# A change to a kernel

A Trainium2 kernel in raw Bass. Each change is traced through the code before it is run; then its result is given, and at the end why.

## The inputs

From the reference program:

~~~python
D_MODEL = 1024
BATCH = 1
SEQ = 512
DEPTH = 2
N_CONV_LAYERS = DEPTH // 2
N_ATTN_LAYERS = DEPTH - N_CONV_LAYERS
CONV_WIDTH = 3
HEAD_DIM = 64
N_HEADS = D_MODEL // HEAD_DIM
BRANCHES = ((128, 1), (512, 4), (2048, 16))
N_BRANCHES = len(BRANCHES)
Q_WIDTH = N_BRANCHES * N_HEADS * HEAD_DIM
D_FF = -(-8 * D_MODEL // (3 * 256)) * 256
ROPE_THETA = 10000.0
RMS_EPS = 1e-6
NEG_INF = -1e30
DEPTH_2 = 1
D_MIX = D_MODEL
N_Q_HEADS = 8
N_KV_HEADS = 2
Q_PER_KV = N_Q_HEADS // N_KV_HEADS
D_ATTN = N_Q_HEADS * HEAD_DIM
D_CONV = D_MIX - D_ATTN
CONV_WIDTH_2 = 31
WINDOW = 128
BLOCK = 128
N_BUCKETS = 32
MAX_EXACT = N_BUCKETS // 2
MAX_DISTANCE = 128
D_FF_2 = int(math.ceil(8 * D_MODEL / 3 / 256) * 256)
EPS = 1e-6
D_Q = N_Q_HEADS * HEAD_DIM
D_KV = N_KV_HEADS * HEAD_DIM
D_IN = D_Q + 2 * D_KV + 2 * D_CONV
_drawn_inputs = setup_inputs
def setup_inputs(seed=0):
    out = dict(first_inputs(seed))
    for name, value in second_inputs(seed + 1).items():
        if name != "x":
            out[name + "_2"] = value
    return out
def setup_inputs(seed=0):
    import zlib
    import numpy as np
    out = dict(_drawn_inputs(seed))
    spreads = {}
    factors = {'ffn_post_g_2': 3.055, 'conv_dw_b_2': 3.68, 'conv_ln_b_2': 7.568, 'attn_sinks_2': 8.0}
    for name, (base, spread) in spreads.items():
        noise = np.random.default_rng([zlib.crc32(name.encode()), seed]).standard_normal(out[name].shape)
        drawn = base * np.exp(spread * noise) if base else spread * noise
        out[name] = __import__('jax').numpy.asarray(drawn.astype(out[name].dtype))
    for name, factor in factors.items():
        out[name] = (out[name] * factor).astype(out[name].dtype)
    return out
~~~

## The kernel

This version passes the check below. Parts that the changes do not touch are left out, as marked.

~~~python
import itertools
import math
from contextlib import ExitStack
import numpy as np
import concourse.bass as bass
from concourse import mybir
F32 = mybir.dt.float32
F32R = mybir.dt.float32r
BF16 = mybir.dt.bfloat16
I32 = mybir.dt.int32
ACT = mybir.ActivationFunctionType
ALU = mybir.AluOpType
AX = mybir.AxisListType
P = 128
S = 512
D = 1024
KC = D // P
D_FF = 2816
FC = D_FF // P
HD = 64
# ... lines 21 to 27 left out
PE_BLOCK = CB - 1
# ... lines 29 to 32 left out
GROUP = 9
# ... lines 34 to 42 left out
QKV = DOWN_A + FC // 2
# ... lines 44 to 67 left out
CDB = CDW + TAPS2 * CB
LNG = CDB + CB
# ... lines 70 to 72 left out
POST_GAIN = [None, G_MIX_POST, G_FFN_POST, G_MIX_POST + KC, G_FFN_POST + KC, G2_MIX_POST, G2_FFN_POST]
# ... lines 74 to 100 left out
class SelfOrder:
    def __init__(self, eng, sem):
        self.eng, self.sem, self.n, self.i, self.per = eng, sem, 0, None, 0
    def mark(self, ins):
        ins.then_inc(self.sem, 1)
        self.n += 1
# ... lines 107 to 109 left out
    def wait(self, back=0):
        self.eng.wait_ge(self.sem, self.value(back))
    def link(self, ins):
        self.mark(ins)
        self.wait()
# ... lines 115 to 127 left out
GROUP_STEPS = [(pair, names) for pair in range(2) for names in PAIR_STEPS]
def interleaved(units, chunks):
    done = 0
    for n, (pair, names) in enumerate(GROUP_STEPS):
        for name in names:
            yield "step", pair, name
# ... lines 134 to 152 left out
def program(nc, x_t, pos, w_all, par, par2, masks, ident_c, zr_c, rel, onehot, skew, out_t):
    ctx = ExitStack()
    with ctx:
# ... lines 156 to 163 left out
        def sem(name):
            return ctx.enter_context(nc.semaphore(name))
# ... lines 166 to 194 left out
        v1s = [sb(f"v1s{b}", [P, 4, 2, 3 * HD], at=v_at + b * 4 * 2 * 3 * HD * 4) for b in range(3)]
# ... lines 196 to 213 left out
        ident = sb("ident", [P, P])
# ... lines 215 to 219 left out
        st = sb("st", [P, 96])
        ACC, TMP, RQ = 0, 3, 5
        p0 = sb("p0", [P, 2, 4, 256], at=work_at)
        pq = sb("pq", [P, 2, 256], at=4 * S * 4 + work_at)
        pt = sb("pt", [P, 2, 256], at=5 * S * 4 + work_at)
        r_pre_p = r_pre[:].rearrange("p (a k) -> p a k", a=2)
        def p_slot(it, a):
            return p0[:, a, it, :] if it < 4 else pq[:, a, :] if it % 2 == 0 else r_pre_p[:, a, :]
        ln_l = sb("ln_l", [P, 2, S], at=work_at)
# ... lines 229 to 234 stand in the diff
        PADDED = TAPS2 - 1 + S
        u_hi = sb("u_hi", [P, PADDED], F32R, at=region + K16 + 4 * S * 4)
        u_lo = sb("u_lo", [P, PADDED], F32R, at=region + 2 * K16 + 4 * S * 4)
        rel_s = sb("rel_s", [P, 8], at=region)
        onehot_s = sb("onehot_s", [P, 384], at=region + 64)
        erow = sb("erow", [P, 384], at=region + 2048)
        pos_i = sb("pos_i", [P, S], I32, at=region + 4096)
# ... lines 242 to 244 left out
        bank = [ctx.enter_context(nc.psum_tensor(f"bank{i}", [P, S], F32)) for i in range(8)]
# ... lines 246 to 302 left out
        at_exp = sem("at_exp")
        at_perm = sem("at_perm")
        at_diff = sem("at_diff")
        at_c0 = sem("at_c0")
        at_cm = sem("at_cm")
        at_scaled = sem("at_scaled")
        at_trans = sem("at_trans")
        at_ptcopy = sem("at_ptcopy")
        at_av = sem("at_av")
# ... lines 312 to 317 stand in the diff
        b_scores = sem("b_scores")
        b_logits = sem("b_logits")
        b_negmax = sem("b_negmax")
        b_exp = sem("b_exp")
        b_prob = sem("b_prob")
        b_trans = sem("b_trans")
        b_ptcopy = sem("b_ptcopy")
# ... lines 325 to 354 left out
        PRE_GAIN = [G_MIX_PRE, G_FFN_PRE, None, G_FFN_PRE + KC, G2_MIX_PRE, G2_FFN_PRE]
        def parts_of(u):
            if not QKV <= u < ATT_OUT:
                return [(slice(0, UNIT), None)]
            lam = (u - QKV) % GROUP
            col = G_MIX_PRE + KC if lam < 6 and lam % 2 == 0 else G_KV
            if lam < 7:
                return [(slice(256 * k, 256 * k + 256), gain(col + k)) for k in range(KC)]
            half = KC // 2
            return [(slice(512 * k, 512 * k + 512), gain(col + half * (lam - 7) + k)) for k in range(half)]
        def gain(col):
            return par_s[:, col:col + 1]
        def pair_count(group, pair, per, n):
            return per * (2 * group + pair) + n
# ... lines 369 to 372 left out
        def piece(n):
            return slice(256 * PIECES[n][0], 256 * PIECES[n][1])
        @block.sync
        def _(sp):
# ... lines 377 to 383 left out
            sp.dma_start(ident[:], ident_c).then_inc(tables_loaded, 16)
            sp.dma_start(zr[:], zr_c).then_inc(tables_loaded, 16)
            sp.dma_start(mask_f[:], masks).then_inc(tables_loaded, 16)
            sp.dma_start(pos_i[:], pos.to_broadcast([P, S])).then_inc(tables_loaded, 16)
# ... lines 388 to 399 left out
        def _(pool):
# ... lines 401 to 403 left out
            for n in range(8):
                pool.wait_ge(unit_done, CONV_IN + 4 + n)
                pool.dma_start(skew[n:n + 1], erow[n:n + 1, :].unsqueeze(1).to_broadcast([1, P, 384])).then_inc(skew_written, 16)
# ... lines 407 to 414 left out
        def _(act):
# ... lines 416 to 428 left out
            def round_parts(u, parts, last):
                for part, g in parts:
                    ins = nc.scalar.activation(w_hi[slot(u)][:, part], w_raw[u % 2][:, part], ACT.Copy,
                                               scale=1.0 if g is None else g)
# ... lines 433 to 439 left out
            def rstd(stat, out, width, ready):
                order.link(nc.scalar.activation(out, stat, ACT.Ln, bias=eps_t[:], scale=1.0 / width))
                nc.scalar.activation(out, out, ACT.Exp, scale=-0.5).then_inc(ready, 1)
# ... lines 443 to 469 left out
            def pre_norm_hi(t, m, c=slice(0, S)):
                scale = 1.0 if PRE_GAIN[t] is None else gain(PRE_GAIN[t] + m)
                nc.scalar.activation(x_hi[:, m, c], h[:, m, c], ACT.Copy, scale=scale).then_inc(xhi_done, 1)
# ... lines 473 to 491 left out
            def ffn(u0, ev, n, sil):
                def pair(l, i=None, first=False):
# ... lines 494 to 498 left out
                    for m in range(2):
                        act.wait_ge(fff_ready, run(i, 4, sil + l + m + 1))
                        c = l + m if i is None else 4 * i + (l + m)
                        nc.scalar.activation(ff_hi[:, c, :], work[:, 4 + m, :], ACT.Copy).then_inc(ffhi_done, 1)
# ... lines 503 to 505 left out
                pair(0, first=True)
                with act.Fori(0, (FC - 2) // 4) as i:
                    pair(2, i)
                    pair(4, i)
# ... lines 510 to 526 left out
            for n, (first, last) in enumerate(PIECES):
                act.wait_ge(first_landed[n], 16 if n == 0 else 32)
                for p in range(2):
# ... lines 530 to 534 left out
                    ins = nc.scalar.activation(w_hi[p][:, piece(n)], w_raw[p][:, piece(n)], ACT.Copy)
# ... lines 536 to 546 left out
            for l in range(12):
# ... lines 548 to 552 left out
                if l % 3 == 2:
                    for m in range(2):
                        b = 2 * (l // 3) + m
                        act.wait_ge(mixf_ready, b + 1)
                        nc.scalar.activation(mix_hi[:, b, :], cg[:, m, :], ACT.Copy).then_inc(mixhi_done, 1)
# ... lines 558 to 569 left out
            pre_norm(2)
            def attend(group, pair, name):
                def cnt(per, n):
                    return pair_count(group, pair, per, n)
                if name[0] == "S":
                    for it, a in itertools.product(SCORED[name], range(2)):
                        act.wait_ge(at_negmax, cnt(16, 2 * it + a + 1))
# ... lines 577 to 595 stand in the diff
                    for j in range(4):
                        at = 64 * (j % 2) + 32 * half
                        act.dma_start(qk[at:at + 32, j // 2::2, :],
                                      qk_next[32 * j:32 * j + 32, half::2, :]).then_inc(qk_moved, 16)
            for lam in range(2, GROUP - 2):
                round_unit(QKV + lam + 2)
            move_qk(0)
# ... lines 603 to 613 left out
            def mix_hi_block(b):
                act.wait_ge(at_out, 2 * b + 3)
                nc.scalar.activation(mix_hi[:, b, :], o_t[:, b, :], ACT.Copy).then_inc(mixhi_done, 1)
# ... lines 617 to 621 left out
            for n, (pair, names) in enumerate(GROUP_STEPS):
                for name in names:
                    attend(3, pair, name)
# ... lines 625 to 631 left out
                if fill and fill[0] == 0 and fill[2]:
# ... lines 633 to 637 left out
                    nc.scalar.activation(part[:, m, :], bank[2 + m % 2][:], ACT.Copy).then_inc(fill_saved, 1)
# ... lines 639 to 651 left out
            for l in range(7):
# ... lines 653 to 658 left out
                if l == 4:
                    act.wait_ge(gated, 1)
                    nc.scalar.activation(u_hi[:], u2[:, PE_BLOCK, 0:PADDED],
                                         ACT.Copy).then_inc(uhi_done, 1)
                    nc.scalar.preload_act_table_set("natural_log_exp_and_others")
            def exponentials(t):
# ... lines 665 to 667 left out
                for hh in range(8):
                    nc.scalar.activation(x[:, hh, lo:256], x[:, hh, lo:256], ACT.Exp, scale=-1.0,
                                         bias=nm2s[t % 2][:, hh:hh + 1],
                                         accum_out=l2s[t % 2][:, hh:hh + 1]).then_inc(b_exp, 1)
                nc.scalar.activation(es2s[t % 2], es2s[t % 2], ACT.Exp).then_inc(b_exp, 1)
            def tile_hi(t):
                act.wait_ge(b_av, t + 1)
                nc.scalar.activation(mix_hi[:, 0:4, t * P:(t + 1) * P],
                                     bank[6][:].rearrange("p (b c) -> p b c", b=4),
                                     ACT.Copy).then_inc(mixhi_done, 1)
            act.wait_ge(v_turned, 1)
            nc.scalar.activation(v2[:].rearrange("p t c -> p (t c)"), bank[4][:], ACT.Copy).then_inc(v2_ready, 1)
            exponentials(0)
            for t in range(4):
# ... lines 682 to 684 left out
                for hh in range(DVE_HEADS[t], 8):
                    act.wait_ge(b_exp, 9 * t + hh + 1)
                    nc.scalar.activation(x[:, hh, lo:256], x[:, hh, lo:256], ACT.Copy,
                                         scale=rl2[:, hh:hh + 1]).then_inc(b_prob, 1)
                if t:
                    act.wait_ge(b_av, t)
                for n in range(4):
                    if n == 2 and t in (1, 2):
# ... lines 693 to 695 left out
                        round_parts(OUT2A, [(slice(UNIT // 2 * (t - 1), UNIT // 2 * t), None)], t == 2)
                    elif n == 2 and t == 3:
                        act.wait_ge(unit_done, DIAG2 + 2)
                        nc.scalar.activation(c2[:, PE_BLOCK, :], bank[7][:], ACT.Identity,
                                             bias=par2_s[:, CDB + PE_BLOCK:CDB + PE_BLOCK + 1]).then_inc(pe_conv_taken, 1)
# ... lines 701 to 703 left out
                    nc.scalar.activation(dst, bank[4 + n % 2][:].rearrange("p (h k) -> p h k", h=2)[:, :, lo:256],
                                         ACT.Copy).then_inc(b_ptcopy, 1)
# ... lines 706 to 709 left out
            def save_part(n):
                act.wait_ge(part_done, n + 1)
                nc.scalar.activation(y[:, 4 + n, :], bank[2 + n % 2][:], ACT.Copy).then_inc(part_saved, 1)
# ... lines 713 to 723 left out
            for b in range(CB):
                act.wait_ge(ln_scaled, b + 1)
                nc.scalar.activation(c2[:, b, :], c2[:, b, :], ACT.Silu, bias=par2_s[:, LNB + b:LNB + b + 1],
                                     scale=par2_s[:, LNG + b:LNG + b + 1]).then_inc(z_done, 1)
                act.wait_ge(z_done, b + 1)
                nc.scalar.activation(x_hi[:, b, :], c2[:, b, :], ACT.Copy).then_inc(zhi_done, 1)
            nc.scalar.preload_act_table_set("natural_log_exp_and_others")
            round_unit(OUT2B)
            for m in range(4):
# ... lines 733 to 736 left out
                nc.scalar.activation(mix_hi[:, 4 + m, :], bank[m][:], ACT.Copy).then_inc(mixhi_done, 1)
# ... lines 738 to 756 left out
            def end_copy(hf, m):
                c = slice(0, S) if m == 0 else HALVES[hf]
                nc.scalar.activation(y[:, m, c], bank[m][:, c], ACT.Copy,
                                     scale=gain(POST_GAIN[6] + m)).then_inc(end_copied, 1)
# ... lines 761 to 776 left out
        def _(dve):
# ... lines 778 to 809 left out
            def xadd_pair(t, n):
# ... lines 811 to 813 left out
                v.tensor_tensor(sq[:, 0:2, :], sq[:, 0:2, :], sq[:, 2 * n:2 * n + 2, :], ALU.add).then_inc(xacc_done, 1)
            def xadd_last(t):
                dve.wait_ge(xacc_done, 4 * t + 3)
                v.tensor_tensor(sq[:, 0, :], sq[:, 0, :], sq[:, 1, :], ALU.add).then_inc(xacc_done, 1)
# ... lines 818 to 822 left out
            def yadd(t, i):
# ... lines 824 to 826 left out
                v.tensor_tensor(work[:, ACC, :], work[:, ACC, :], work[:, 1 + (i - 1) % 2, :],
                                ALU.add).then_inc(yacc_done, 1)
# ... lines 829 to 831 left out
            def post_norm(t):
# ... lines 833 to 844 left out
                for i, m in enumerate(Y_ORDER[t]):
                    if m not in IN_PSUM[t]:
                        y_ready(t, i)
                        if t == 5:
                            dve.wait_ge(part_saved, m - 3)
                            v.tensor_tensor(y[:, m, :], y[:, m, :], bank[OUT2_BANK[m]][:], ALU.add).then_inc(y_copied, 1)
# ... lines 851 to 862 left out
            def post_norm_summed():
                def block_sum(m):
                    y_ready(3, m)
                    v.tensor_tensor(y[:, m, :], part[:, m, :], bank[m][:], ALU.add).then_inc(y_copied, 1)
                def squares_sum(a, b, c=slice(0, S)):
                    dve.wait_ge(ysq_done, squared_count(3, max(a, b)))
                    v.tensor_tensor(y_sq[:, a, c], y_sq[:, a, c], y_sq[:, b, c], ALU.add).then_inc(yacc_done, 1)
# ... lines 870 to 878 left out
            def residual(t, m, c=slice(0, S)):
# ... lines 880 to 883 left out
                v.tensor_tensor(h[:, m, c], h[:, m, c], work[:, TMP + m % 2, c], ALU.add).then_inc(h_ready, 1)
# ... lines 885 to 907 left out
            def ffn(u0, ev, t, sil):
                def pair(l, i=None, first=False):
# ... lines 910 to 921 left out
                    v.tensor_tensor(work[:, 4, :], work[:, 4, :], work[:, 2, :], ALU.mult).then_inc(fff_ready, 1)
                    dve.wait_ge(evac, run(i, 4, ev + l + 2))
                    v.tensor_tensor(work[:, 5, :], work[:, 5, :], work[:, 3, :], ALU.mult).then_inc(fff_ready, 1)
# ... lines 925 to 969 left out
            v.tensor_scalar(erow[0:8, :], bank[2][0:8, 0:384], HD ** 0.5, None, ALU.mult).then_inc(b_rowcopied, 1)
# ... lines 971 to 973 left out
            v.tensor_copy(ident_b[:], ident[:]).then_inc(casts_ready, 1)
# ... lines 975 to 988 left out
            for l in range(12):
# ... lines 990 to 1023 left out
                else:
# ... lines 1025 to 1034 left out
                    for m in range(2):
                        v.tensor_tensor(cg[:, m, :], cg[:, m, :], cv[:, m, :], ALU.mult).then_inc(mixf_ready, 1)
# ... lines 1037 to 1052 left out
            v.tensor_tensor(cos_t[:], cos_t[:], r_pre[:], ALU.mult)
            order.mark(v.tensor_tensor(sin_t[:], sin_t[:], r_pre[:], ALU.mult))
            order.wait()
            v.memset(cm, 0.0).then_inc(at_out, 1)
            def rotate_first(lam, b, group):
                f = 1.0 if lam % 2 else HD ** -0.5
                if group or lam:
                    dve.wait_ge(rope_done, 6 * group + lam)
                v.scalar_tensor_tensor(turned[:, 0, :], b[0][:], f, cos_t[:], ALU.mult, ALU.mult)
                return v.scalar_tensor_tensor(turned[:, 3, :], b[0][:], f, sin_t[:], ALU.mult, ALU.mult)
            def rotate_second(lam, b, group):
                br, is_k = lam // 2, lam % 2
                f = 1.0 if is_k else HD ** -0.5
                dst = [qk_next[:, 4 * br + 2 * is_k + n, :] for n in range(2)]
                if br:
                    dst = [d.rearrange("p (r n) -> p n r", r=4) for d in dst]
                def seen(slot):
                    t_ = turned[:, slot, :]
                    return t_.rearrange("p (n r) -> p n r", r=4) if br else t_
                v.scalar_tensor_tensor(turned[:, 1, :], b[1][:], f, sin_t[:], ALU.mult, ALU.mult)
                v.scalar_tensor_tensor(turned[:, 2, :], b[1][:], f, cos_t[:], ALU.mult, ALU.mult).then_inc(evac, 1)
                dve.wait_ge(evac, EV_QKV + EV_GROUP * group + lam + 1)
                v.tensor_tensor(dst[0], seen(0), seen(1), ALU.subtract)
                v.tensor_tensor(dst[1], seen(2), seen(3), ALU.add).then_inc(rope_done, 1)
            def take_v(br, t, src):
                src = src.rearrange("p (a c d) -> p a c d", a=2, c=2)
                col = r_col[:, (4 if br == 0 else 0) + t:(4 if br == 0 else 0) + t + 1]
                dst = v1s[br][:, t, :, :].rearrange("p a (c d) -> p a c d", c=3)[:, :, 0:3:2, :]
                return v.tensor_scalar(dst, src, col, None, ALU.mult)
# ... lines 1082 to 1085 left out
            def take_v12(t):
                for br in (1, 2):
                    ins = take_v(br, t, V12_BANKS[t][:, (br - 1) * 256:br * 256])
# ... lines 1089 to 1093 left out
            def attend(group, pair, name):
                def cnt(per, n):
                    return pair_count(group, pair, per, n)
                if name[0] == "S":
                    if name == "S0":
                        dve.wait_ge(at_out, cnt(2, 1))
                    for it, a in itertools.product(SCORED[name], range(2)):
# ... lines 1101 to 1103 left out
                        dve.wait_ge(at_scores, cnt(8, 2 * (it // 2) + a + 1))
                        if it >= 6:
                            dve.wait_ge(at_trans, cnt(16, 2 * (it - 6) + a + 1))
                        v.tensor_tensor_reduce(p_slot(it, a)[:, lo:256], scores_of(it, a, lo),
                                               mask_b[:, m0:m0 + 256 - lo], -1.0,
                                               -NEG if it < 4 else nm0r[:, n:n + 1], ALU.add, ALU.min,
                                               (nm0 if it < 4 else nm)[:, n:n + 1]).then_inc(at_negmax, 1)
                    if pair == 0 and name == "S1":
                        take_v12(3)
                    if name == "S7":
                        dve.wait_ge(at_negmax, cnt(16, 16))
                        v.tensor_tensor(cdiff, nm, nm0r, ALU.subtract).then_inc(at_diff, 1)
                elif name == "MAXPERM":
                    dve.wait_ge(at_perm, cnt(2, 1))
                    order.link(v.tensor_copy(nm0r, bank[4][:, 0:8]))
                elif name[0] == "T":
# ... lines 1120 to 1122 left out
                    for a in range(2):
                        dve.wait_ge(at_trans, cnt(16, 2 * k + a + 1))
                        if k:
                            dve.wait_ge(at_av, cnt(16, 2 * (k - 1) + a + 1))
                        if it < 4:
# ... lines 1128 to 1130 left out
                            if c == 1:
                                v.tensor_copy(dst[:, 0], src[:, 0]).then_inc(at_ptcopy, 1)
                            else:
                                v.tensor_copy(dst, src).then_inc(at_ptcopy, 1)
                        else:
                            v.tensor_copy(pt[:, a, :], bank[4 + a][:, 0:256]).then_inc(at_ptcopy, 1)
                elif name == "FACTOR":
                    dve.wait_ge(at_c0, cnt(1, 1))
                    for j in range(4):
                        rows = slice(32 * j, 32 * j + 32)
                        dst = cm[rows, :].rearrange("p (r j a) -> p r j a", r=4, j=4)[:, :, j, :]
                        ins = v.tensor_copy(dst, c0[rows, :].rearrange("p (r a) -> p r a", r=4))
                    ins.then_inc(at_cm, 1)
# ... lines 1144 to 1149 stand in the diff
                            dve.wait_ge(at_exp, cnt(16, 2 * t + a + 1))
# ... lines 1151 to 1163 stand in the diff
                    dve.wait_ge(unit_done, QKV + lam + 1)
                if lam < 6:
                    rotate_first(lam, banks_of(lam), 0)
                    rotate_second(lam, banks_of(lam), 0)
                elif lam == 6:
                    v.tensor_copy(r_col[:], bank[2][:, 0:8]).then_inc(rcol_ready, 1)
# ... lines 1170 to 1178 stand in the diff
                    rest_unit(QKV + GROUP)
            for g in range(1, 4):
                u0 = QKV + GROUP * g
                if g > 1:
                    rest_unit(u0)
                take_v12_banks(g - 1)
                dve.wait_ge(unit_done, u0)
# ... lines 1186 to 1216 left out
            for n, (pair, names) in enumerate(GROUP_STEPS):
                if n == 31:
                    dve.wait_ge(at_av, 16 * KC)
                    dve.wait_ge(w_rounded, FFN_B + 2)
                    rest_parts(FFN_B + 1, quarters(FFN_B + 1)[0:2], False)
                for name in names:
                    attend(3, pair, name)
# ... lines 1224 to 1243 left out
                if FILL_B <= n < FILL_B + KC and n != 25:
                    for m in (5, 6) if n == 26 else (n - FILL_B,):
# ... lines 1246 to 1250 left out
                        v.tensor_tensor(part[:, m, :], part[:, m, :], bank[2 + m % 2][:],
                                        ALU.add).then_inc(fill_added, 1)
# ... lines 1253 to 1261 left out
            order.mark(v.tensor_scalar(nsink, par2_s[:, SINK:SINK + 8], -1.0, None, ALU.mult))
# ... lines 1263 to 1270 left out
            for pair in zip(first, beside):
                taps += pair
            for pair in zip(second[6:], third[15:]):
                taps += pair
# ... lines 1275 to 1285 left out
            def conv_signal():
                order.wait()
                v.tensor_copy(st[:, 64:65], st[:, 0:1]).then_inc(conv_ready, 1)
# ... lines 1289 to 1328 left out
            def logits(t):
# ... lines 1330 to 1338 left out
                v.tensor_tensor(es2s[t % 2], par2_s[:, SINK:SINK + 8], nm2, ALU.add).then_inc(b_negmax, 1)
# ... lines 1340 to 1347 left out
            for t in range(4):
# ... lines 1349 to 1354 left out
                v.reciprocal(rl2, l2s[t % 2]).then_inc(rl2_ready, 1)
                dve.wait_ge(rl2_ready, t + 1)
                for hh in range(DVE_HEADS[t]):
                    v.tensor_scalar(x[:, hh, lo:256], x[:, hh, lo:256], rl2[:, hh:hh + 1], None,
                                    ALU.mult).then_inc(b_prob_dve, 1)
# ... lines 1360 to 1374 left out
            for b in range(CB):
                v.scalar_tensor_tensor(c2[:, b, :], bank[0][:], -1.0 / C2, c2[:, b, :],
                                       ALU.mult, ALU.add).then_inc(ln_cent, 1)
            total = ln_squares[:, 0:2, :].rearrange("p a n -> p (a n)")
            for b in range(1, CB):
# ... lines 1380 to 1382 left out
                v.tensor_tensor(total, total, ln_squares[:, 2 * b:2 * b + 2, :].rearrange("p a n -> p (a n)"),
                                ALU.add).then_inc(ln_sqsum, 1)
            rest_unit(PW2)
            dve.wait_ge(ln_r, 1)
            for b in range(CB):
                dve.wait_ge(ln_cent, b + 1)
                dve.wait_ge(ln_sq, b + 1)
                v.tensor_tensor(c2[:, b, :], c2[:, b, :], work[:, 5, :], ALU.mult).then_inc(ln_scaled, 1)
# ... lines 1391 to 1404 left out
            def end_add(i):
# ... lines 1406 to 1409 left out
                v.tensor_tensor(a, a, b, ALU.add).then_inc(end_acc, 1)
            def end_pairs(n):
# ... lines 1412 to 1414 left out
                v.tensor_tensor(work[:, 3, :], work[:, 3, :], work[:, 1 if n else 4, :], ALU.add).then_inc(end_acc, 1)
            def end_rows(hf, q):
                return slice(4 * q, 4 * q + 4), HALVES[hf]
            def end_scale(hf, q):
                rows, c = end_rows(hf, q)
# ... lines 1420 to 1422 left out
                v.tensor_tensor(y[:, rows, c], y[:, rows, c], r, ALU.mult).then_inc(end_scaled, 1)
            def end_residual(hf, q):
                c = HALVES[hf]
                dve.wait_ge(end_scaled, 2 * hf + q + 1)
                for _, first, last in [x for x in END_PARTS if x[0] == hf and x[1] // 4 == q]:
                    v.tensor_tensor(h[:, first:last, c], h[:, first:last, c], y[:, first:last, c],
                                    ALU.add).then_inc(end_ready, 1)
# ... lines 1430 to 1441 left out
        def _(pe):
            mm = nc.tensor.matmul
# ... lines 1444 to 1473 left out
            def xstat(t):
                pe.wait_ge(xacc_done, 4 * (t + 1))
                mm(bank[3][:], ones[:], sq[:, 0, :], start=True, stop=True).then_inc(xstat_done, 1)
# ... lines 1477 to 1543 left out
            def rows(u, c, hi, lo, start=False, i=None, taken={}, banks=range(KC)):
# ... lines 1545 to 1553 left out
            def last_rows(t, u, c, hi, lo, banks=range(KC), parts=(0, 1)):
# ... lines 1555 to 1568 left out
                for hf, c in enumerate(HALVES):
                    mm(bank[bank_of_sum(t, hf)][:, c], ones[:], work[:, 0, c], start=True, stop=False)
                    pe.wait_ge(ysq_done, squared_count(t, KC - 1 + hf))
                    mm(bank[bank_of_sum(t, hf)][:, c], ones[:], work[:, 2, c], start=False, stop=True).then_inc(ystat_done, 1)
# ... lines 1573 to 1605 left out
            def last_halves(u):
                pe.wait_ge(w_split, u + 1)
                for hf in range(2):
                    for m in range(hf, KC):
                        c = slice(0, S) if m == 0 else HALVES[hf]
# ... lines 1611 to 1619 left out
            def down(t, u0, ev, base):
                for c in range(2):
                    pe.wait_ge(ff_ready, base + 2 * c + 2)
                    rows(u0 + c, c, ff_hi, ff_lo, start=c == 0, taken={0: ev - 2, 4: ev - 1, 6: ev} if c == 0 else {})
                with pe.Fori(0, 4) as i:
                    for c in (2, 3):
                        pe.wait_ge(ff_ready, run(i, 4, base + 2 * c + 2))
                        rows(u0 + c, c, ff_hi, ff_lo, i=i)
# ... lines 1628 to 1632 left out
            def projection(t, u0, ev, ready):
                for c in range(4):
                    pe.wait_ge(mix_ready, ready[c])
                    if c < 3:
                        rows(u0 + c, c, mix_hi, mix_lo, start=c == 0,
# ... lines 1638 to 1642 left out
            for _ in range(FIRST_WARM):
                mm(bank[0][:, 0:P], ones[:], ones[:], start=True, stop=True)
# ... lines 1645 to 1655 left out
            def v0_unit(u):
                pe.wait_ge(w_split, u + 1)
                for t in range(4):
                    cols = slice(t * P, (t + 1) * P)
# ... lines 1660 to 1663 left out
            def v12_unit(u, half):
                pe.wait_ge(w_split, u + 1)
                for t in range(4):
                    cols = slice(t, S, 4)
# ... lines 1668 to 1674 left out
            def attend(group, pair, name):
                def cnt(per, n):
                    return pair_count(group, pair, per, n)
                if name[0] == "S":
# ... lines 1679 to 1681 left out
                    for a in range(2):
                        if first:
                            pe.wait_ge(at_negmax, cnt(16, 2 * (first - 1) + a + 1))
                    parts = []
                    for it in (first, first + 1):
                        t = it % 4
                        keys = slice((t - 1) * P if t else 0, (t + 1) * P)
                        if it < 4:
                            parts.append((t, 0, keys, P if it == 0 else 0))
                        else:
                            parts += [(t, br, slice(t * P, (t + 1) * P), (br - 1) * P) for br in (1, 2)]
                    for n, (t, br, keys, lo) in enumerate(parts):
                        for a in range(2):
                            rows_ = slice(HD * a, HD * a + HD)
                            at = 256 * (t % 2) + lo
                            ins = mm(bank[a][:, at:at + keys.stop - keys.start], qk[rows_, 4 * br + pair, t * P:(t + 1) * P],
                                     qk[rows_, 4 * br + 2 + pair, keys], start=True, stop=True)
                            if n == len(parts) - 1:
                                ins.then_inc(at_scores, 1)
                elif name[0] == "T":
                    it = int(name[1])
                    k = ITEM_ORDER[it]
                    for a in range(2):
                        if it < 4:
                            pe.wait_ge(at_scaled, cnt(8, 2 * it + a + 1))
                        else:
                            pe.wait_ge(at_exp, cnt(16, 2 * it + a + 1))
                        src = p_slot(it, a)
                        if k:
                            pe.wait_ge(at_ptcopy, cnt(16, 2 * (k - 1) + a + 1))
                        elif pair == 0:
                            pe.wait_ge(v12_taken, 3 * group + 2)
                        for c in range(1 if it == 0 else 0, 2):
                            ins = nc.tensor.transpose(bank[4 + a][:, c * P:(c + 1) * P],
                                                      src[:, c * P:(c + 1) * P], ident[:])
                        ins.then_inc(at_trans, 1)
                elif name[0] == "V":
                    it = int(name[1])
                    k = ITEM_ORDER[it]
                    t = it % 4
                    if k == 0:
# ... lines 1723 to 1743 stand in the diff
                    pe.wait_ge(at_negmax, cnt(16, 8))
                    for r in range(4):
                        for j in range(4):
                            ins = mm(bank[4][32 * j:32 * j + 32, 2 * r:2 * r + 2], ident[:, r::4],
                                     nm0[:, 2 * j:2 * j + 2], start=True, stop=True)
# ... lines 1749 to 1754 stand in the diff
                    ins.then_inc(at_perm, 1)
            for lam in range(2, 6):
                if lam == 3:
                    pe.wait_ge(xr_ready, 3)
                unit(QKV + lam, lam, EV_QKV)
            pe.wait_ge(evac, EV_QKV + 4)
            for n in range(8):
                cols = slice(n, S, 4) if n < 4 else slice((n - 4) * P, (n - 3) * P)
                ins = mm(bank[2][:, n:n + 1], r_pre[0:1, cols], ones[0:1, 0:1], start=True, stop=True)
# ... lines 1764 to 1768 left out
            for g in range(1, 4):
# ... lines 1770 to 1789 left out
                pe.wait_ge(at_ptcopy, 32 * g)
# ... lines 1791 to 1817 left out
            for n, (pair, names) in enumerate(GROUP_STEPS):
                for name in names:
                    attend(3, pair, name)
# ... lines 1821 to 1829 left out
                    pe.wait_ge(w_split, ATT_OUT + 4)
                    pe.wait_ge(mix_ready, 2 * KC - 1)
                    pe.wait_ge(at_negmax, 16 * KC)
                if 28 <= n < 30:
                    m = n - 28
                    products(bank[m][:], weights(ATT_OUT + 3, m * P), mix_hi[:, 6, :], mix_lo[:, 6, :], True, False)
            for m in range(2, KC):
                if m == 2:
                    pe.wait_ge(fill_added, KC)
                elif m == 4:
                    pe.wait_ge(at_ptcopy, 16 * KC)
                elif m == 6:
                    pe.wait_ge(at_out, 2 * KC + 1)
                products(bank[m][:], weights(ATT_OUT + 3, m * P), mix_hi[:, 6, :], mix_lo[:, 6, :], True, False)
            pe.wait_ge(mix_ready, 2 * KC)
            last_rows(3, ATT_OUT + 3, 3, mix_hi, mix_lo, parts=(1,))
            ffn(3, FFN_B, EV_FFN_B)
            down(4, DOWN_B, EV_IN2, FC)
            seam_units(4, IN2)
            for l in range(2, 7):
                if l == 3:
# ... lines 1851 to 1863 left out
            def scores2(t):
# ... lines 1865 to 1867 left out
                for b in range(4):
                    for kv in range(2):
                        rows_ = slice(HD * kv, HD * kv + HD)
                        at = (b % 2) * 256
                        ins = mm(bank[2 * kv + b // 2][:, at + lo:at + 256], q2[rows_, b, t * P:(t + 1) * P],
                                 k2[rows_, (t - 1) * P + lo:(t + 1) * P], start=True, stop=True)
# ... lines 1874 to 1878 left out
            for t in range(4):
                ins = nc.tensor.transpose(bank[4][:, t * P:(t + 1) * P], work[:, 0, t * P:(t + 1) * P], ident[:])
# ... lines 1881 to 1885 left out
            for t in range(4):
                for rd in range(2):
                    if t or rd:
                        pe.wait_ge(b_ptcopy, 4 * t + 2 * rd)
                    for hh in range(4 * rd, 4 * rd + 4):
# ... lines 1891 to 1894 left out
                        for c in range(1 if t == 0 else 0, 2):
                            ins = nc.tensor.transpose(bank[4 + hh % 4 // 2][:, (hh % 2) * 256 + c * P:(hh % 2) * 256 + c * P + P],
                                                      p2s[t % 2][:, hh, c * P:(c + 1) * P], ident[:])
# ... lines 1898 to 1902 left out
                for hh in range(8):
# ... lines 1904 to 1906 left out
                    for c in range(1 if t == 0 else 0, 2):
                        out = bank[6][HD * (hh % 2):HD * (hh % 2) + HD, (hh // 2) * P:(hh // 2 + 1) * P]
                        at = (hh % 2) * 256 + c * P
                        ins = mm(out, v2[:, t - 1 + c, kv * HD:(kv + 1) * HD], pt2[:, hh // 2, at:at + P],
# ... lines 1911 to 1935 left out
            for b in (PE_BLOCK, 0):
                mm(bank[0][:], ones[:], c2[:, b, :], start=b == PE_BLOCK, stop=False)
# ... lines 1938 to 2009 left out
        for br in range(3):
# ... lines 2011 to 2038 left out
def constants():
# ... lines 2040 to 2045 left out
    ident = np.eye(P, dtype=np.float32)
# ... lines 2047 to 2056 left out
    return masks, ident, zr, onehot, np.tile(inv_freq, 4)[:, None]
def kernel(**inputs):
# ... lines 2059 to 2061 left out
    masks, ident, zr, onehot, inv_freq = constants()
# ... lines 2063 to 2090 left out
~~~

## The check

Each version is built for the chip and then run in the instruction-level simulator with its race detector on. The run must end, and the outputs must be finite and agree with the reference within bounds. A version can fail by a data race, a semaphore race, a deadlock, NaN or inf, wrong values, a read of memory that it has not written, or a refusal by the build. The simulator fills memory that was never written with NaN and refuses most reads of bytes that still belong to an earlier tile.

## Change 1, to the kernel above

~~~diff
--- before.py
+++ after.py
@@ -229,6 +229,7 @@
         pt2 = sb("pt2", [P, 4, S], at=work_at)
         nm0, nm0r, nm, c0, c0n, cm, cdiff = (st[:, 0:8], st[:, 8:16], st[:, 16:24], st[:, 24:32],
                                       st[:, 32:40], st[:, 40:72], st[:, 72:80])
+        l_own, l_far, l_inv = st[:, 80:88], st[:, 88:96], st[:, 8:16]
         nm2s, l2s, es2s = [[st[:, at + 8 * n:at + 8 * n + 8] for n in range(2)] for at in (0, 16, 32)]
         nsink, rl2 = st[:, 48:56], st[:, 56:64]
         ln_squares = p2s[0]
@@ -312,6 +313,8 @@
         at_rl = sem("at_rl")
         at_out = sem("at_out")
         v12_bank = sem("v12_bank")
+        at_inv = sem("at_inv")
+        at_spread = sem("at_spread")
         v12_taken = sem("v12_taken")
         b_row = sem("b_row")
         b_rowcopied = sem("b_rowcopied")
@@ -577,19 +580,14 @@
                         part = p_slot(it, a)[:, P if it == 0 else 0:256]
                         n = 2 * (it % 4) + a
                         nc.scalar.activation(part, part, ACT.Exp, scale=-1.0,
-                                             bias=(nm0 if it < 4 else nm)[:, n:n + 1]).then_inc(at_exp, 1)
+                                             bias=(nm0 if it < 4 else nm)[:, n:n + 1],
+                                             accum_out=(l_own if it < 4 else l_far)[:, n:n + 1]).then_inc(at_exp, 1)
                 elif name == "FACTOR":
                     act.wait_ge(at_diff, cnt(1, 1))
                     nc.scalar.activation(c0, cdiff, ACT.Exp).then_inc(at_c0, 1)
                 elif name == "V3":
-                    for a in range(2):
-                        act.wait_ge(at_av, cnt(16, 15 + a))
-                        l_rows = slice(HD, P) if a == 0 else slice(0, HD)
-                        o_rows = slice(0, HD) if a == 0 else slice(HD, P)
-                        nc.scalar.activation(ln_l[o_rows, a, :], bank[6 + a][l_rows, :], ACT.Ln).then_inc(at_rl, 1)
-                        act.wait_ge(at_rl, cnt(4, 2 * a + 1))
-                        nc.scalar.activation(ln_l[o_rows, a, :], ln_l[o_rows, a, :], ACT.Exp,
-                                             scale=-1.0).then_inc(at_rl, 1)
+                    act.wait_ge(at_spread, cnt(1, 1))
+                    nc.scalar.activation(ln_l[:, 0, :], bank[5][:], ACT.Copy).then_inc(at_rl, 1)
             def move_qk(group):
                 act.wait_ge(rope_done, 6 * group + 6)
                 for half in range(2):
@@ -1144,6 +1142,10 @@
                 elif name == "FACTORPERM":
                     dve.wait_ge(at_perm, cnt(2, 2))
                     order.link(v.tensor_copy(c0n, bank[5][:, 0:8]))
+                    order.link(v.tensor_tensor(cdiff, bank[5][:, 8:16], c0, ALU.mult))
+                    dve.wait_ge(at_exp, cnt(16, 16))
+                    order.link(v.tensor_tensor(cdiff, cdiff, l_far, ALU.add))
+                    v.reciprocal(l_inv, cdiff).then_inc(at_inv, 1)
                     for t in range(4):
                         lo = P if t == 0 else 0
                         for a in range(2):
@@ -1151,13 +1153,14 @@
                             v.tensor_scalar(p0[:, a, t, lo:256], p0[:, a, t, lo:256],
                                             c0n[:, 2 * t + a:2 * t + a + 1], None, ALU.mult).then_inc(at_scaled, 1)
                 elif name == "OUT":
+                    dve.wait_ge(at_rl, cnt(1, 1))
                     for a in range(2):
-                        dve.wait_ge(at_rl, cnt(4, 2 * a + 2))
+                        dve.wait_ge(at_av, cnt(16, 15 + a))
                         rows = slice(0, HD) if a == 0 else slice(HD, P)
                         blk = 2 * group + pair
                         dst = o_t[rows, blk, :].rearrange("p (n r) -> p r n", r=4)
                         v.tensor_tensor(dst, bank[6 + a][rows, :].rearrange("p (r n) -> p r n", r=4),
-                                        ln_l[rows, a, :].rearrange("p (r n) -> p r n", r=4),
+                                        ln_l[rows, 0, :].rearrange("p (r n) -> p r n", r=4),
                                         ALU.mult).then_inc(at_out, 1)
             for lam in range(GROUP):
                 if lam < 7:
@@ -1170,9 +1173,6 @@
                     dve.wait_ge(rcol_ready, 1)
                     order.wait()
                     take_v0()
-                if lam == 3:
-                    for b in range(3):
-                        order.mark(v.memset(v1s[b][:, :, :, HD:2 * HD], 1.0))
                 if 2 <= lam <= GROUP - 3:
                     rest_unit(QKV + lam + 2)
                 if lam == 7:
@@ -1723,21 +1723,31 @@
                         pe.wait_ge(at_out, cnt(2, 1))
                         if pair == 0:
                             pe.wait_ge(evac, EV_QKV + EV_GROUP * (group + 1))
-                    for a in range(2):
-                        pe.wait_ge(at_ptcopy, cnt(16, 2 * k + a + 1))
-                        for c in range(1 if it == 0 else 0, 2):
-                            br = 0 if it < 4 else 1 + c
-                            tile = t - 1 + c if it < 4 else t
-                            vv = v1s[br][:, tile, pair, a * HD:a * HD + P]
+                    pe.wait_ge(at_ptcopy, cnt(16, 2 * k + 2))
+                    if it == 3:
+                        pe.wait_ge(at_inv, cnt(1, 1))
+                        for r in range(4):
+                            for a in range(2):
+                                n = 2 * r + a
+                                ins = mm(bank[5][HD * a:HD * a + HD, r * P:(r + 1) * P],
+                                         l_inv[:, n:n + 1].to_broadcast([P, HD]), ident[:], start=True, stop=True)
+                        ins.then_inc(at_spread, 1)
+                    for c in range(1 if it == 0 else 0, 2):
+                        br = 0 if it < 4 else 1 + c
+                        tile = t - 1 + c if it < 4 else t
+                        for a in range(2):
+                            vv = v1s[br][:, tile, pair, 2 * a * HD:2 * a * HD + HD]
                             rhs = pt[:, a, c * P:(c + 1) * P]
+                            rows_ = slice(HD * a, HD * a + HD)
                             if it < 4:
-                                out = bank[6 + a][:].rearrange("p (r n) -> p r n", r=4)[:, :, 32 * t:32 * t + 32]
+                                out = bank[6 + a][rows_, :].rearrange("p (r n) -> p r n", r=4)[:, :, 32 * t:32 * t + 32]
                                 rhs = rhs.rearrange("p (r i) -> p r i", r=4)
                             else:
-                                out = bank[6 + a][:, t * P:(t + 1) * P]
+                                out = bank[6 + a][rows_, t * P:(t + 1) * P]
                             ins = mm(out, vv, rhs, start=k == 0 and c == 0, stop=k == 7 and c == 1,
                                      skip_group_check=True)
-                        ins.then_inc(at_av, 1)
+                            if c == 1:
+                                ins.then_inc(at_av, 1)
                 elif name == "MAXPERM":
                     if pair == 0:
                         pe.wait_ge(v12_taken, 3 * group + 1)
@@ -1749,6 +1759,11 @@
                     ins.then_inc(at_perm, 1)
                 elif name == "FACTORPERM":
                     pe.wait_ge(at_cm, cnt(1, 1))
+                    pe.wait_ge(at_exp, cnt(16, 8))
+                    for r in range(4):
+                        for j in range(4):
+                            mm(bank[5][32 * j:32 * j + 32, 8 + 2 * r:10 + 2 * r], ident[:, r::4],
+                               l_own[:, 2 * j:2 * j + 2], start=True, stop=True)
                     for r in range(4):
                         ins = mm(bank[5][:, 0:8], zr[:, 3 - r:3 - r + P], cm[:, 8 * r:8 * r + 8],
                                  start=r == 0, stop=r == 3)
~~~

### Trace

1. Hunks in order.
- Line 229: `l_own` = st 80:88, `l_far` = st 88:96, `l_inv` = st 8:16 (the columns of `nm0r`).
- Line 312: semaphores `at_inv` and `at_spread`.
- ACT: the exps gain `accum_out`. V3 becomes one Copy from `bank[5]` to `ln_l[:, 0, :]`, with one `at_rl` increment per pair instead of four.
- DVE FACTORPERM: builds `cdiff` from `bank[5][:, 8:16]`, then `l_inv`.
- DVE OUT: waits `at_rl` once and `at_av` 15 + a, and reads `ln_l[rows, 0, :]`.
- DVE: the memset of ones in `v1s` goes.
- PE V: M falls from 128 to 64, with loop order c then a. In V3 eight matmuls spread `l_inv` over all of `bank[5]`, then increment `at_spread`.
- PE FACTORPERM: 16 small matmuls of `l_own` into `bank[5]` columns 8:16.

2. Is the denominator right? Output row 32j+i, column 2r+a is `l_own[4i+r, 2j+a]`, the same permutation as MAXPERM. `nm` and `nm0r` are negated maxima, so `c0` = exp(nm - nm0r) rescales the own sum. Adding `l_far`, whose index is 2*(it%4)+a in permuted order, gives the denominator. The exp of item 0 covers P:256 only, matching its scores. The values agree.

3. Is the spread right? out[64a+i, 128r+q] = l_inv[q, 2r+a]. Bank 6+a holds permuted block r in columns 128r onward, so rows and columns match. DVE takes rows 0:64 for a=0 and 64:128 for a=1.

4. Are ones still needed? The new `vv` takes columns 0:64 for a=0 and 128:192 for a=1. `take_v` writes sections 0 and 2 (`[:, :, 0:3:2, :]`), exactly those. The middle is no longer read in V.

5. Accumulation flags. k=0 with c=0 starts banks 6 and 7 separately, on rows 0:64 and 64:128. The start clears the written-bits of the quadrants it touches over the whole bank (the Trainium skill's PSUM page), and later matmuls overwrite or add as needed. In FACTORPERM every `l_own` product is complete before the zr group starts; clearing bits leaves data, so columns 8:16 survive. In the spread each product is a group of its own.

6. Operand rules. Outputs start at partitions 32j, 0 and 64, which are legal column tiles, and N is at most 128. DVE reads one PSUM tensor per instruction. The zero-step stationary `l_inv[:, n:n+1].to_broadcast([P, HD])` keeps dim 0 at one partition row, and no stated rule forbids its later step.

7. Small-buffer reuse on first, middle and last pair. Is `cdiff` overwritten while ACT reads it? ACT's exp increments `at_c0`, DVE then `at_cm`, PE then `at_perm`, and DVE writes afterwards: ordered. Does `l_inv` cover a live `nm0r`? Its readers are DVE's reduces and subtraction, covered by `at_negmax` 16 and `at_diff`'s chain. The next `nm0r` write needs `at_perm` from a later PE matmul; matmuls complete in program order, so the spread's read is over. Next pair's exps follow `at_negmax`, which follows DVE's S0 wait `at_out >= cnt(2, 1)`, so `l_own` and `l_far` are free. Other users of st 80:96 would stand in left-out lines; none is printed.

8. Is `ln_l[:, 0, :]` still p0? It covers p0's a=0, items 0 and 1. PE reaches V3's spread after `at_ptcopy` 16, so all transposes of p0 are done. ACT writes after `at_spread`: closed.

9. Counts and deadlock. `at_exp` remains 16 per pair. `at_diff` comes from S7 after all 16 `at_negmax`, and ACT's exps need none of FACTORPERM's results. `at_rl` goes up once per pair and OUT waits cnt(1, 1). `at_av` still goes up at c==1 once per a, 16 per pair. V3 waits `at_inv`, whose increment precedes the scalings that T0 needs. No cycle shows.

10. `bank[5]` inside a pair. The spread overwrites T3's result after `at_ptcopy` cnt(16, 16): closed. ACT then reads all of `bank[5]` after `at_spread`. For pair 1, T4 has no ptcopy wait (k is 0), but it waits `at_exp`, behind `at_negmax`, `at_out` and `at_rl` of pair 0, so that read has finished.

11. `bank[5]` after the last pair (group 3, pair 1). Who writes it next? The tail on PE is:
`for m in range(2, KC)`: m=2 waits `fill_added` KC, m=4 waits `at_ptcopy` 16*KC, m=6 waits `at_out` 2*KC+1. `products(bank[m][:], ...)` at m=5 writes `bank[5]`.
The wait for 128 `at_ptcopy` was the release of banks 4 and 5 when DVE's copy was their last reader. PE already passed that value before it issued the spread. The new last reader is ACT's `activation(ln_l[:, 0, :], bank[5][:], ACT.Copy)`, whose completion raises only `at_rl`. PE waits on no `at_rl` in printed lines.

12. Could another wait cover it? `fill_added` KC: at n == 26 the fills are m 5 and 6, so FILL_B is 20 and m=7 falls at n=27, while the step loop reaches at least n=31 (`if n == 31`). DVE issues these adds before the last OUT and none depends on the last `at_rl`. The `at_out` 17 wait covers the copy through OUT (1 + 2*8 = 17), but stands at m == 6, after m=5 has been issued. The helper `products` is left out; the calls are printed with their waits outside it. PE queue order does not order ACT's read. So ACT's read of `bank[5]` and PE's write at m=5 have no edge.

13. The same appears between groups: `pe.wait_ge(at_ptcopy, 32 * g)` stands before left-out PE work. T4's wait on `v12_taken` for pair 0 suggests bank 4 or 5 is refilled there. With lines 1791 to 1817 left out, this only supports step 11.

14. Weighing. Arithmetic, layouts and counts hold. The surviving fault is the missing edge from ACT's new PSUM read to PE's next use of `bank[5]`, visible in the tail and probable already after group 0. Even if the copy usually finishes first, nothing orders the pair, so the detector should report it before any value is compared. The forecast is a data race on `bank[5]`.

Verdict before the run: it fails with a data race (chance of passing: 10 in 100).

### Result

The version failed with a data race.

~~~text
PsumBankConflict: PSUM bank conflict (core 0): Activation READ(bank5) and the earlier PE WRITE(bank5) both use PSUM bank 5, partitions 0-31, and nothing orders them: the earlier instruction is PE instruction #5529 and engine Activation is only synchronized with PE instructions through #5515.
Prior Instruction I-10433 :  PE Matmult out=[dt.float32@bank5_set:[[512, 128], [1, 512]]] in=[dt.float32r@mix_hi_67_set+3072:[[4096, 128], [1, 512]], dt.float32r@w_hi0_52_set+640:[[2048, 128], [1, 128]]] start_tensor_calc=True stop_tensor_calc=False tile_size=(128, 128) tile_position=(0, 0) 
Current Instruction I-1277 : ACT Activation wait:S[at_spread]>=8 out=[dt.float32@ln_l_105_set:[[1024, 128], [1, 512]]] in=[dt.float32@bank5_set:[[512, 128], [1, 512]], 0, 1, 0] func=ActivationFunctionType.Copy  update:S[at_rl]++1
~~~

## Trying a fix

Steps 11 and 12 found it: the PE write at `w_hi0` offset 640 = 5 * 128 is the product m=5, and the ACT read behind `at_spread` 8 is the last pair's Copy. PE needs `at_rl` 8 before m=5; m=4 uses another bank, m=6 comes too late.

~~~diff
--- before.py
+++ after.py
@@ -1854,4 +1854,6 @@
                 elif m == 4:
                     pe.wait_ge(at_ptcopy, 16 * KC)
+                elif m == 5:
+                    pe.wait_ge(at_rl, KC)
                 elif m == 6:
                     pe.wait_ge(at_out, 2 * KC + 1)
~~~

Eight pairs raise `at_rl` to 8, which is KC, and that increment follows the Copy's read of `bank[5]`. The spread is issued before the tail, and m=6 already needs this Copy through `at_out`, so no deadlock is expected. The run reported no conflict in groups 0 to 2, so the wait between groups stays. A left-out line that expects the old `at_rl` count, or uses st 80:96, could still fail. Chance of passing: 85 in 100.

The patched version passed the check.

The run confirms that one wait, `at_rl` 8 before m=5, is enough for the check; the patched version was not run on a chip. It cures the fault and keeps the whole change. What it gives up is that m=5 can no longer be issued before the last Copy has completed. No printed place is shown to need another wait; between groups the order rests on left-out lines.

## Why change 1 failed

A wait protects a bank only if its count comes after the last read. Before the change DVE's copy was that read, and `at_ptcopy` followed it.

A chip could be harmed too: the Trainium skill's PSUM page says a PE write and a ScalarE read in one bank and quadrant at the same time raise `PSUM_COLLISION`, mostly with wrong data read. A write that lands before the read replaces the reciprocals.

The trace in hindsight. Step 11 decided it, with step 12 ruling out `fill_added` and `at_out`. One guess fell: step 14's "probable already after group 0", resting on the left-out lines of step 13, is not borne out, since the patched version adds no wait between groups and the check finds no fault there. Step 10's chain through `at_exp`, `at_negmax`, `at_out` and `at_rl` holds in the code, and the patched version passes with no wait added for pair 1.

To carry over. When a change gives a PSUM bank a new last reader on another engine, check every later writer of that bank, the code after the loop included, for a wait that follows that reader's own completion, directly or through other engines; a count that the writer's engine passed before the new data was written protects nothing.
